# A change to a kernel

A Trainium2 kernel in Tile. Each change is traced through the code before it is run; then its result is given, and at the end why.

## The inputs

From the reference program:

~~~python
D_MODEL = 2048
BATCH = 1
SEQ = 256
DEPTH = 1
N_MEM = 256
D_MIX = D_MODEL
D_CONV = 3 * D_MIX // 8
D_POOL = 3 * D_MIX // 8
D_XATT = D_MIX // 4
CONV_HEAD_DIM = 128
CONV_HEADS = D_CONV // CONV_HEAD_DIM
CONV_WIDTH = 3
POOL_WINDOWS = (2, 4, 8, 16)
POOL_GROUPS = len(POOL_WINDOWS)
POOL_GROUP_DIM = D_POOL // POOL_GROUPS
XATT_HEADS = 4
XATT_HEAD_DIM = D_XATT // XATT_HEADS
D_FF = ((8 * D_MODEL // 3 + 255) // 256) * 256
FFN_CONV_WIDTH = 3
D_IN = 3 * D_CONV + D_POOL + D_XATT
EPS = 1e-6
HEAD_DIM = 128
MIX_WIDTH = D_MODEL
A_HEADS = MIX_WIDTH // (2 * HEAD_DIM)
B_HEADS = MIX_WIDTH // (2 * HEAD_DIM)
A_WIDTH = A_HEADS * HEAD_DIM
B_WIDTH = B_HEADS * HEAD_DIM
DIFF_DIM = HEAD_DIM // 2
IN_WIDTH = 3 * A_WIDTH + 3 * B_WIDTH
DILATED_CONFIGS = ((128, 1), (512, 4), (2048, 16))
ROPE_THETA = 500000.0
ROPE_FRACTION = 4
D_FF_2 = ((-(-8 * D_MODEL // 3) + 255) // 256) * 256
Q_BLOCK = 128
RMS_EPS = 1e-6
SUBLN_EPS = 1e-5
NEG_INF = -1e30
def setup_inputs(seed=0):
    out = dict(first_inputs(seed))
    for name, value in second_inputs(seed + 1).items():
        if name != "x":
            out[name + "_2"] = value
    return out
def setup_inputs(seed=0):
    import zlib
    import numpy as np
    out = dict(_drawn_inputs(seed))
    spreads = {}
    factors = {'g_mem': 8.0,
     'ffn_conv_b': 5.265,
     'norm_attn_2': 2.68,
     'subln_2': 5.867,
     'norm_ffn_2': 4.275,
     'norm_final_2': 2.761}
    for name, (base, spread) in spreads.items():
        noise = np.random.default_rng([zlib.crc32(name.encode()), seed]).standard_normal(out[name].shape)
        drawn = base * np.exp(spread * noise) if base else spread * noise
        out[name] = __import__('jax').numpy.asarray(drawn.astype(out[name].dtype))
    for name, factor in factors.items():
        out[name] = (out[name] * factor).astype(out[name].dtype)
    return out
~~~

## The kernel

This version passes the check below.

~~~python
import math
from contextlib import ExitStack
import numpy as np
import concourse.bass as bass
import concourse.tile as tile
from concourse import mybir
from concourse._compat import with_exitstack
F32 = mybir.dt.float32
F32R = mybir.dt.float32r
I32 = mybir.dt.int32
AF = mybir.ActivationFunctionType
ALU = mybir.AluOpType
AX = mybir.AxisListType
PSUM = bass.MemoryType.PSUM
P = 128
D = 2048
S = 256
KT = D // P
DC = 768
DFF = 5632
FT = DFF // P
PARTS = ((0, 16), (16, 30), (30, 44))
UB = 16
EPS = 1e-6
SUBLN_EPS = 1e-5
WINDOWS = (2, 4, 8, 16)
PAD = 16
POOL_PAIRS = ((0, (0, 1)), (1, (0, 1, 2)), (2, (1, 2)), (3, (3, 4)), (4, (3, 4, 5)), (5, (4, 5)))
LAST_TILES = (12, 18, 13, 19, 14, 20, 15, 21, 16, 22, 23, 17)
GAINS = ("g_mix", "g_mem", "g_ffn", "g_final", "norm_attn_2", "norm_ffn_2", "norm_final_2")
C_CONVW = 16 * len(GAINS)
C_PSCALE = C_CONVW + 18
C_FCW = C_PSCALE + 6
C_FCB = C_FCW + 3 * 2 * FT
C_SUBLN = C_FCB + 2 * FT
NCOL = C_SUBLN + 1
K_IDENT = 0
K_INVK = K_IDENT + P
K_PTBL = K_INVK + 6
K_COSA = K_PTBL + 6 * PAD
K_SINA = K_COSA + S
K_COSB = K_SINA + S
K_SINB = K_COSB + S
K_BIAS = K_SINB + S
NK = K_BIAS + 2 * S
def _rope_table(rot):
    inv = np.float32(500000.0) ** (-np.arange(0, rot, 2, dtype=np.float32) / np.float32(rot))
    ang = inv.astype(np.float32)[:, None] * np.arange(S, dtype=np.float32)[None, :]
    return np.cos(ang), np.sin(ang)
def late_order(ms, ks, late=2):
    ms, ks = list(ms), list(ks)
    if not late:
        return [(m, k) for m in ms for k in ks]
    both = [(m, k) for part in (ks[:-late], ks[-late:]) for m in ms[:2] for k in part]
    return both + [(m, k) for m in ms[2:] for k in ks]
def constants():
    k = np.zeros((P, NK), np.float32)
    k[:, K_IDENT:K_IDENT + P] = np.eye(P, dtype=np.float32)
    for j in range(6):
        for p in range(P):
            w = WINDOWS[(j * P + p) // 192]
            k[p, K_INVK + j] = 1.0 / w
            k[p, K_PTBL + j * PAD:K_PTBL + (j + 1) * PAD] = 1.0 / np.minimum(np.arange(PAD) + 1.0, w)
    c, s = _rope_table(32)
    k[:, K_COSA:K_COSA + S] = 1.0
    k[0:16, K_COSA:K_COSA + S] = c
    k[16:32, K_COSA:K_COSA + S] = c
    k[0:16, K_SINA:K_SINA + S] = -s
    k[16:32, K_SINA:K_SINA + S] = s
    c, s = _rope_table(16)
    k[:, K_COSB:K_COSB + S] = 1.0
    for b in (0, 64):
        k[b:b + 8, K_COSB:K_COSB + S] = c
        k[b + 8:b + 16, K_COSB:K_COSB + S] = c
        k[b:b + 8, K_SINB:K_SINB + S] = -s
        k[b + 8:b + 16, K_SINB:K_SINB + S] = s
    i = np.arange(S)
    d = np.abs(i[:, None] - i[None, :])
    n = (d <= 64).astype(np.float64) + (d % 4 == 0) + (d % 16 == 0)
    bias = np.where(n > 0, np.log(np.maximum(n, 1.0)), -1e30).astype(np.float32)
    k[:, K_BIAS:] = bias.reshape(2, P, S).transpose(1, 0, 2).reshape(P, 2 * S)
    return k
@with_exitstack
def tile_two_blocks(ctx: ExitStack, tc: tile.TileContext, a: dict, out: bass.AP):
    nc = tc.nc
    pool = lambda name, bufs, **kw: ctx.enter_context(tc.tile_pool(name=name, bufs=bufs, **kw))
    cst = pool("cst", 1)
    wraw_p = pool("wraw", 3)
    whi_p = pool("whi", 4)
    wlo_p = pool("wlo", 4)
    big = pool("big", 1)
    t1 = pool("t1", 14)
    qk_p = pool("qk", 6)
    t2 = pool("t2", 4)
    pl_p = pool("pl", 1)
    sm = pool("sm", 4)
    acc_p = pool("acc", 4, space=PSUM)
    s_p = pool("s_ps", 2, space=PSUM)
    m_p = pool("m_ps", 2, space=PSUM)
    kc = cst.tile([P, NK], F32, name="kc")
    vec = cst.tile([P, NCOL], F32, name="vec")
    ones = cst.tile([P, P], F32, name="ones")
    ident = kc[:, K_IDENT:K_IDENT + P]
    X = big.tile([P, KT, S], F32, name="X")
    A = big.tile([P, KT, 2 * S], F32R, name="A")
    def gain(name, kt):
        c = GAINS.index(name) * KT + kt
        return vec[:, c:c + 1]
    def col(c):
        return vec[:, c:c + 1]
    units = []
    posts = {}
    extras = {}
    running = []
    def post(t, fn):
        posts.setdefault(t, []).append(fn)
    def extra(t, fn):
        extras.setdefault(t, []).append(fn)
    def stage(t):
        for g in running[:]:
            if next(g, running) is running:
                running.remove(g)
        for fn in posts.pop(t, ()):
            g = fn()
            if g is not None and next(g, running) is not running:
                running.append(g)
    raws = {}
    halves = {}
    HB = UB * P // 2
    def prefetch(i):
        if i < len(units) and i not in raws:
            src, width, _ = units[i]
            raw = wraw_p.tile([P, UB * P], F32, tag="raw", name=f"raw{i}")
            pieces = 4 if i == 0 else 1
            n = width // pieces
            for q in range(pieces):
                nc.sync.dma_start(raw[:, q * n:(q + 1) * n], src[:, q * n:(q + 1) * n])
            raws[i] = raw
    def split_hi(j):
        i, second = divmod(j, 2)
        c0 = HB * second
        if i >= len(units) or c0 >= units[i][1]:
            return
        n = min(units[i][1] - c0, HB)
        hi = whi_p.tile([P, HB], F32R, tag="hi", name=f"hi{j}")
        nc.scalar.activation(hi[:, :n], raws[i][:, c0:c0 + n], AF.Copy)
        halves[j] = (hi, None)
    def split_lo(j):
        i, second = divmod(j, 2)
        c0 = HB * second
        if i >= len(units) or c0 >= units[i][1]:
            return
        n = min(units[i][1] - c0, HB)
        hi = halves[j][0]
        lo = wlo_p.tile([P, HB], F32R, tag="lo", name=f"lo{j}")
        nc.vector.tensor_tensor(out=lo[:, :n], in0=raws[i][:, c0:c0 + n], in1=hi[:, :n].bitcast(F32), op=ALU.subtract)
        halves[j] = (hi, lo)
    def weights(i, c0, c1):
        j = 2 * i + c0 // HB
        hi, lo = halves[j]
        c = slice(c0 % HB, (c1 - 1) % HB + 1)
        return hi[:, c], lo[:, c]
    def add_unit(src, width, emit):
        units.append((src, width, emit))
        return len(units) - 1
    def ws_units(src, blocks, done, ready=0):
        accs = {}
        for u in range(0, len(blocks), UB):
            part = blocks[u:u + UB]
            def emit(i, q, part=part):
                for b, (m, mov, st, sp) in list(enumerate(part))[4 * q:4 * q + 4]:
                    if st:
                        accs[m] = acc_p.tile([P, 2 * S], F32, tag="acc", name="acc")
                    hi, lo = weights(i, b * P, (b + 1) * P)
                    a, x = accs[m], mov()
                    if not sp:
                        nc.tensor.matmul(a, lhsT=hi, rhs=x, start=st, stop=False)
                    nc.tensor.matmul(a[:, S:], lhsT=lo, rhs=x[:, :S], start=False, stop=False)
                    if sp:
                        nc.tensor.matmul(a, lhsT=hi, rhs=x, start=st, stop=True)
            i = add_unit(src[u // UB], len(part) * P, emit)
            for b, (m, _, _, sp) in enumerate(part):
                if sp:
                    post(max(4 * i + b // 4 + 1, ready), lambda m=m: done(m, accs.pop(m)))
    act_movs = [lambda kt=kt: A[:, kt, :] for kt in range(KT)]
    def full_blocks(ms, movs, late=2):
        n = len(movs)
        return [(m, movs[k], k == 0, k == n - 1) for m, k in late_order(ms, range(n), late)]
    def vs_units(src, act, done, ready=0):
        accs = []
        for g in range(KT // 4):
            def emit(i, b, g=g):
                if g == 0 and b == 0:
                    for _ in range(2):
                        ac = acc_p.tile([P, 512], F32, tag="acc", name="acc")
                        accs.append(ac)
                kt = 4 * g + b
                x = act()[:, kt, :]
                hi, lo = weights(i, b * 512, (b + 1) * 512)
                for t in range(2):
                    xh, xl = x[:, t * P:(t + 1) * P], x[:, S + t * P:S + (t + 1) * P]
                    nc.tensor.matmul(accs[t], lhsT=xh, rhs=hi, start=kt == 0, stop=False)
                    nc.tensor.matmul(accs[t], lhsT=xh, rhs=lo, start=False, stop=False)
                    nc.tensor.matmul(accs[t], lhsT=xl, rhs=hi, start=False, stop=kt == KT - 1)
            i = add_unit(src[g], UB * P, emit)
        for t in range(2):
            post(max(4 * i + 4, ready) + t, lambda t=t: done(t, accs[t]))
    def rsqrt_small(src, n, scale, eps):
        v = sm.tile([P, n], F32, tag=f"rs_v{n}", name="rs_v")
        y = sm.tile([P, n], F32, tag=f"rs_y{n}", name="rs_y")
        t = sm.tile([P, n], F32, tag=f"rs_t{n}", name="rs_t")
        nc.vector.tensor_scalar(out=v, in0=src, scalar1=scale, scalar2=eps, op0=ALU.mult, op1=ALU.add)
        nc.vector.tensor_scalar(out=y.bitcast(I32), in0=v.bitcast(I32), scalar1=-0.5, scalar2=float(0x5F3759DF),
                                op0=ALU.mult, op1=ALU.add)
        for _ in range(3):
            nc.vector.tensor_tensor(out=t, in0=y, in1=y, op=ALU.mult)
            nc.vector.scalar_tensor_tensor(out=t, in0=t, scalar=-0.5, in1=v, op0=ALU.mult, op1=ALU.mult)
            nc.vector.scalar_tensor_tensor(out=y, in0=t, scalar=1.5, in1=y, op0=ALU.add, op1=ALU.mult)
        return y
    class Norm:
        def __init__(self, name, n=KT):
            self.sq = big.tile([P, S], F32, tag="sq", name=f"sq_{name}", bufs=1)
            self.R = big.tile([P, S], F32, tag="R", name=f"R_{name}", bufs=2)
            self.n, self.of = 0, n
        def add(self, x):
            self.n += 1
            if self.n == 1:
                nc.scalar.activation(self.sq, x, AF.Square)
                return
            q = t1.tile([P, S], F32, tag="t", name="sqt")
            nc.scalar.activation(q, x, AF.Square)
            if self.n < self.of:
                nc.gpsimd.tensor_tensor(out=self.sq, in0=self.sq, in1=q, op=ALU.add)
            else:
                self.last = q
        def columns(self, dst):
            for t in range(2):
                x = slice(t * P, (t + 1) * P)
                nc.tensor.matmul(dst[:, t:t + 1], lhsT=self.sq[:, x], rhs=ones[:, 0:1], start=True, stop=False)
                nc.tensor.matmul(dst[:, t:t + 1], lhsT=self.last[:, x], rhs=ones[:, 0:1], start=False, stop=True)
        def sums(self):
            self.ps = m_p.tile([P, 512], F32, tag="m", name="nps")
            self.columns(self.ps)
        def solve(self):
            self.r = rsqrt_small(self.ps[:, 0:2], 2, 1.0 / D, EPS)
            self.dg = t1.tile([P, 2, P], F32, tag="t", name="dg")
            for t in range(2):
                nc.vector.tensor_scalar(out=self.dg[:, t, :], in0=ident, scalar1=self.r[:, t:t + 1], scalar2=None,
                                        op0=ALU.mult)
        def spread(self):
            self.ps2 = m_p.tile([P, 512], F32, tag="m", name="nps2")
            nc.tensor.matmul(self.ps2[:, :S], lhsT=ones, rhs=self.dg.rearrange("p a b -> p (a b)"),
                             start=True, stop=True)
        def keep(self):
            nc.scalar.activation(self.R, self.ps2[:, :S], AF.Copy)
        def at(self, t):
            extra(t + 2, self.sums)
            post(t + 3, self.solve)
            extra(t + 7, self.spread)
            post(t + 8, self.keep)
            return t + 8
    class TwoNorms(Norm):
        def __init__(self, name):
            super().__init__(name)
            self.inner = Norm.__new__(Norm)
            self.inner.sq = big.tile([P, S], F32, tag="sq2", name=f"sq2_{name}", bufs=1)
            self.inner.n, self.inner.of = 0, KT
            self.R1 = self.inner.sq
        def sums(self):
            self.ps = m_p.tile([P, 512], F32, tag="m", name="nps")
            self.columns(self.ps)
            self.inner.columns(self.ps[:, 2:])
        def solve(self):
            r1 = rsqrt_small(self.ps[:, 2:4], 2, 1.0 / D, EPS)
            ms = sm.tile([P, 2], F32, tag="ms", name="ms")
            nc.vector.tensor_tensor(out=ms, in0=self.ps[:, 0:2], in1=r1, op=ALU.mult)
            nc.vector.tensor_tensor(out=ms, in0=ms, in1=r1, op=ALU.mult)
            r2 = rsqrt_small(ms, 2, 1.0 / D, EPS)
            self.r = sm.tile([P, 2], F32, tag="r12", name="r12", bufs=1)
            nc.vector.tensor_tensor(out=self.r, in0=r1, in1=r2, op=ALU.mult)
            self.dg = t2.tile([P, 2, 2, P], F32, tag="t2", name="dg2")
            for n, r in enumerate((self.r, r1)):
                for t in range(2):
                    nc.vector.tensor_scalar(out=self.dg[:, n, t, :], in0=ident, scalar1=r[:, t:t + 1], scalar2=None,
                                            op0=ALU.mult)
        def spread(self):
            self.ps2 = m_p.tile([P, 512], F32, tag="m", name="nps2")
            nc.tensor.matmul(self.ps2, lhsT=ones, rhs=self.dg.rearrange("p n a b -> p (n a b)"), start=True, stop=True)
        def keep(self):
            nc.scalar.activation(self.R, self.ps2[:, :S], AF.Copy)
            nc.scalar.activation(self.R1, self.ps2[:, S:], AF.Copy)
    def put_act(kt, g, x, a):
        hi = a[:, kt, :S]
        nc.vector.tensor_scalar(out=hi, in0=x, scalar1=g, scalar2=None, op0=ALU.mult)
        nc.vector.scalar_tensor_tensor(out=a[:, kt, S:], in0=x, scalar=g, in1=hi.bitcast(F32),
                                       op0=ALU.mult, op1=ALU.subtract)
    def put_pair(hl, src, scale=None):
        h = hl[:, :S]
        if scale is None:
            nc.scalar.activation(h, src, AF.Copy)
            yield
            nc.vector.tensor_tensor(out=hl[:, S:], in0=src, in1=h.bitcast(F32), op=ALU.subtract)
        else:
            nc.scalar.activation(h, src, AF.Copy, scale=scale)
            yield
            nc.vector.scalar_tensor_tensor(out=hl[:, S:], in0=src, scalar=scale, in1=h.bitcast(F32),
                                           op0=ALU.mult, op1=ALU.subtract)
    def whole(acc, dst=None):
        z = t1.tile([P, S], F32, tag="t", name="z")
        nc.scalar.activation(z, acc[:, S:], AF.Copy)
        yield
        nc.vector.tensor_tensor(out=z if dst is None else dst, in0=acc[:, :S], in1=z, op=ALU.add)
        return z if dst is None else dst
    def scaled(acc, R, dst=None):
        z = yield from whole(acc)
        d = z if dst is None else dst
        nc.vector.tensor_tensor(out=d, in0=z, in1=R, op=ALU.mult)
        return d
    def scores(q, k, parts=(slice(0, P),)):
        ps = [s_p.tile([P, 2, S], F32, tag="s", name="s_ps") for _ in parts]
        for t in range(2):
            for c, pp in enumerate(parts):
                nc.tensor.matmul(ps[c][:, t, :], lhsT=q[pp, t * P:(t + 1) * P], rhs=k[pp, :], start=True, stop=True)
        return ps
    def softmax(src, scale, normalise=True):
        mx = sm.tile([P, 2], F32, tag="mx", name="mx")
        nc.vector.tensor_reduce(out=mx, in_=src, op=ALU.max, axis=AX.X, negate=True)
        if scale != 1.0:
            nc.vector.tensor_scalar(out=mx, in0=mx, scalar1=scale, scalar2=None, op0=ALU.mult)
        yield
        p = t2.tile([P, 2, S], F32, tag="t2", name="probs")
        su = sm.tile([P, 2], F32, tag="su", name="su")
        for t in range(2):
            nc.scalar.activation(p[:, t, :], src[:, t, :], AF.Exp, bias=mx[:, t:t + 1], scale=scale,
                                 accum_out=su[:, t:t + 1])
        yield
        rs = sm.tile([P, 2], F32, tag="rsu", name="rsu")
        nc.vector.reciprocal(out=rs, in_=su)
        if normalise:
            for t in range(2):
                nc.scalar.activation(p[:, t, :], p[:, t, :], AF.Copy, scale=rs[:, t:t + 1])
        return p, rs
    def head_times(t0, s0, s1, s2, s3, s4, s5):
        extra(t0, s0)
        post(t0 + 2, s1)
        extra(t0 + 6, s2)
        post(t0 + 8, s3)
        extra(t0 + 9, s4)
        post(t0 + 11, s5)
    def transposed(p):
        ps = m_p.tile([P, 2, S], F32, tag="m", name="pT_ps")
        for j in range(2):
            for t in range(2):
                nc.tensor.transpose(ps[:, j, t * P:(t + 1) * P], p[:, t, j * P:(j + 1) * P], ident)
        return ps
    def kept_t(ps):
        pt = t2.tile([P, 2, S], F32, tag="t2", name="pT")
        nc.scalar.activation(pt, ps, AF.Copy)
        return pt
    stg = big.tile([P, KT + KT * S], F32, tag="stg", name="mem")
    gm = stg[:, :KT]
    mem_t = stg[:, KT:].rearrange("p (k t) -> p k t", k=KT)
    M = big.tile([P, KT, 2 * S], F32R, tag="mix", name="M")
    lam_in = t2.tile([P, 4, 64], F32, tag="t2", name="lam_in")
    def load_mem(k0, k1):
        c = slice(KT + k0 * S if k0 else 0, KT + k1 * S)
        nc.sync.dma_start(stg[:, c], a["mem"][:, c])
    def first_units():
        n = 4 * P
        for i in range(3):
            raws[i] = wraw_p.tile([P, UB * P], F32, tag="raw", name=f"raw{i}")
            for q in range(4):
                load_mem(4 * i + q, 4 * i + q + 1)
                nc.sync.dma_start(raws[i][:, q * n:(q + 1) * n], units[i][0][:, q * n:(q + 1) * n])
        load_mem(12, 16)
        warm = m_p.tile([P, 512], F32, tag="m", name="warm")
        for _ in range(9):
            nc.tensor.matmul(warm[:, :P], lhsT=ones, rhs=ones, start=True, stop=True)
        for j in range(4):
            hi = whi_p.tile([P, HB], F32R, tag="hi", name=f"hi{j}")
            lo = wlo_p.tile([P, HB], F32R, tag="lo", name=f"lo{j}")
            for q in range(2):
                c = slice(q * n, (q + 1) * n)
                r = raws[j // 2][:, (j % 2) * HB + q * n:(j % 2) * HB + (q + 1) * n]
                nc.scalar.activation(hi[:, c], r, AF.Copy)
                mem_act(2 * j + q)
                nc.vector.tensor_tensor(out=lo[:, c], in0=r, in1=hi[:, c].bitcast(F32), op=ALU.subtract)
            halves[j] = (hi, lo)
    def constant_loads():
        nc.sync.dma_start(kc[:, :K_COSA], a["kc"][:, :K_COSA])
        nc.sync.dma_start(vec, a["vec"])
    def x_load(q):
        nc.sync.dma_start(X[:, 4 * q:4 * q + 4, :], a["x"][:, 4 * q:4 * q + 4, :])
    def later_loads():
        nc.sync.dma_start(lam_in.rearrange("p a b -> p (a b)"), a["lam"].partition_broadcast(P))
        nc.sync.dma_start(kc[:, K_COSA:], a["kc"][:, K_COSA:])
    lam = cst.tile([P, 1], F32, name="lam")
    slg = cst.tile([P, 1], F32, name="slg")
    def lambdas():
        pr = t2.tile([P, 2, 64], F32, tag="t2", name="lam_pr")
        li = lam_in.rearrange("p (a b) d -> p a b d", b=2)
        nc.vector.tensor_tensor(out=pr, in0=li[:, :, 0, :], in1=li[:, :, 1, :], op=ALU.mult)
        sl = sm.tile([P, 2], F32, tag="lam_s", name="lam_s", bufs=1)
        nc.vector.tensor_reduce(out=sl, in_=pr, op=ALU.add, axis=AX.X)
        nc.scalar.activation(sl, sl, AF.Exp)
        lam0 = 0.8 - 0.6 * math.exp(-0.3 * 0)
        nc.vector.scalar_tensor_tensor(out=lam, in0=sl[:, 0:1], scalar=lam0, in1=sl[:, 1:2],
                                       op0=ALU.add, op1=ALU.subtract)
        nc.vector.tensor_scalar(out=slg, in0=col(C_SUBLN), scalar1=1.0 - lam0, scalar2=None, op0=ALU.mult)
    n_mem = Norm("mem")
    n_x = Norm("x")
    kqv = {}
    def mem_act(kt):
        put_act(kt, gm[:, kt:kt + 1], mem_t[:, kt, :], M)
    def mem_sq(kt):
        n_mem.add(mem_t[:, kt, :])
    def x_act(kt):
        put_act(kt, gain("g_mix", kt), X[:, kt, :], A)
        n_x.add(X[:, kt, :])
    def new_kqv():
        kqv["t"] = big.tile([P, 12 * S], F32, tag="stg", name="kqv")
    def k_sb(h):
        return kqv["t"][:, h * S:(h + 1) * S]
    def v_sb(t):
        return kqv["t"][:, (4 + 2 * t) * S:(6 + 2 * t) * S]
    def q_sb(h):
        return kqv["t"][:, (8 + h) * S:(9 + h) * S]
    post(1, constant_loads)
    for kt in range(8, KT):
        post((6 if kt < 12 else 10) + kt % 4 // 2, lambda kt=kt: mem_act(kt))
    for kt in range(KT):
        post(4 + kt // 2, lambda kt=kt: mem_sq(kt))
    r_mem = n_mem.at(11)
    post(r_mem, new_kqv)
    mem_mov = [lambda kt=kt: M[:, kt, :] for kt in range(KT)]
    def mem_v_done(t, acc):
        nc.scalar.activation(v_sb(t), acc, AF.Copy, scale=n_mem.r[:, t:t + 1])
    vs_units(a["w_v"], lambda: M, mem_v_done, ready=r_mem)
    ws_units(a["w_k"], full_blocks(range(4), mem_mov), lambda h, acc: scaled(acc, n_mem.R, k_sb(h)), ready=r_mem)
    for q in range(4):
        post(4 * q + 3, lambda q=q: x_load(q))
    post(20, later_loads)
    for kt in range(KT):
        post(14 + kt, lambda kt=kt: x_act(kt))
    post(40, lambdas)
    r_x = n_x.at(29)
    mix = {}
    def new_mix():
        mix["t"] = big.tile([P, KT, 2 * S], F32R, tag="mix", name="mix")
    u_q = len(units)
    assert u_q == 8
    post(4 * u_q, new_mix)
    ws_units(a["w_in"], full_blocks(range(4), act_movs), lambda h, acc: scaled(acc, n_x.R, q_sb(h)), ready=r_x)
    att_scale = 1.0 / math.sqrt(P)
    def xatt_head(h, t0):
        st = {}
        def s0():
            st["s"] = scores(q_sb(h), k_sb(h))[0]
        def s1():
            st["p"], _ = yield from softmax(st["s"], att_scale)
        def s2():
            st["tp"] = transposed(st["p"])
        def s3():
            st["pt"] = kept_t(st["tp"])
        def s4():
            o = m_p.tile([P, 512], F32, tag="m", name="o_ps")
            for j in range(2):
                nc.tensor.matmul(o[:, :S], lhsT=v_sb(j)[:, h * P:(h + 1) * P], rhs=st["pt"][:, j, :],
                                 start=j == 0, stop=j == 1)
            st["o"] = o
        def s5():
            yield from put_pair(mix["t"][:, 12 + h, :], st["o"][:, :S])
        head_times(t0, s0, s1, s2, s3, s4, s5)
    for h in range(4):
        xatt_head(h, 4 * u_q + 12 + 9 * h)
    pooled_hl = {}
    pads = [pl_p.tile([P, PAD + S], F32, name=f"pad{j}") for j in range(3)]
    def clear_pads():
        for t in pads:
            nc.gpsimd.memset(t[:, :PAD], 0.0)
    post(4, clear_pads)
    def pooled(j, acc):
        v, s, o = pads
        lo_w = WINDOWS[(j * P) // 192]
        hi_w = WINDOWS[(j * P + P - 1) // 192]
        yield from scaled(acc, n_x.R, v[:, PAD:])
        yield
        cur, nxt = v, s
        w = 1
        while w < hi_w:
            nc.vector.tensor_tensor(out=nxt[:, PAD:], in0=cur[:, PAD:], in1=cur[:, PAD - w:PAD + S - w], op=ALU.add)
            if lo_w <= w:
                nc.vector.tensor_copy(nxt[0:64, PAD:], cur[0:64, PAD:])
            prev = cur
            cur = nxt
            nxt = o if prev is v else prev
            w *= 2
            if w == 4:
                yield
        sm_t = cur
        yield
        pf = t1.tile([P, S], F32, tag="t", name="pf")
        nc.vector.scalar_tensor_tensor(out=pf, in0=sm_t[:, PAD:], scalar=kc[:, K_INVK + j:K_INVK + j + 1],
                                       in1=v[:, PAD:], op0=ALU.mult, op1=ALU.subtract)
        nc.vector.tensor_tensor(out=pf[:, :PAD], in0=sm_t[:, PAD:2 * PAD],
                                in1=kc[:, K_PTBL + j * PAD:K_PTBL + (j + 1) * PAD], op=ALU.mult)
        nc.vector.tensor_tensor(out=pf[:, :PAD], in0=pf[:, :PAD], in1=v[:, PAD:2 * PAD], op=ALU.subtract)
        pooled_hl[j] = qk_p.tile([P, 2 * S], F32R, tag="qk", name=f"poolHL{j}")
        yield from put_pair(pooled_hl[j], pf)
    ws_units(a["w_in"][4:], full_blocks(range(6), act_movs, 0), pooled, ready=r_x)
    conv = {}
    def conv_z(m, acc):
        i, what = divmod(m, 3)
        z = yield from scaled(acc, n_x.R)
        conv[what] = z
        if what == 1:
            u = conv[0]
            nc.vector.tensor_tensor(out=u, in0=conv[0], in1=z, op=ALU.mult)
            conv["c"] = yield from causal(u, [col(C_CONVW + 3 * i + j) for j in range(3)], None)
        elif what == 2:
            o = t1.tile([P, S], F32, tag="t", name="co")
            nc.vector.tensor_tensor(out=o, in0=conv["c"], in1=z, op=ALU.mult)
            yield from put_pair(mix["t"][:, i, :], o)
    def causal(z, w, b):
        c = t1.tile([P, S], F32, tag="t", name="c")
        if b is None:
            nc.scalar.activation(c, z, AF.Copy, scale=w[2])
        else:
            nc.scalar.activation(c, z, AF.Identity, scale=w[2], bias=b)
        yield
        for s in (1, 2):
            nc.vector.scalar_tensor_tensor(out=c[:, s:], in0=z[:, :S - s], scalar=w[2 - s], in1=c[:, s:],
                                           op0=ALU.mult, op1=ALU.add)
        return c
    ws_units(a["w_in"][10:], full_blocks(range(12), act_movs), conv_z, ready=r_x)
    def pool_out(j, acc):
        z = yield from whole(acc)
        yield from put_pair(mix["t"][:, 6 + j, :], z, scale=col(C_PSCALE + j))
    def conv_or_pool(m, acc):
        return pool_out(m - 18, acc) if m >= 18 else conv_z(m, acc)
    last_blocks = []
    for m in LAST_TILES:
        if m < 18:
            last_blocks += full_blocks([m], act_movs, 0)
        else:
            j, ins = POOL_PAIRS[m - 18]
            last_blocks += [(m, (lambda i=i: pooled_hl[i]), i == ins[0], i == ins[-1]) for i in ins]
    ws_units(a["w_mix"], last_blocks, conv_or_pool, ready=r_x)
    def residual(gname, norm, scaled_to=None):
        def add(dst, m, acc):
            nc.vector.tensor_tensor(out=dst, in0=acc[:, :S], in1=X[:, m, :], op=ALU.add)
            nc.vector.tensor_tensor(out=dst, in0=acc[:, S:], in1=dst, op=ALU.add)
        def twice(m, acc):
            x = t1.tile([P, S], F32, tag="t", name="xr")
            add(x, m, acc)
            nc.vector.tensor_scalar(out=X[:, m, :], in0=x, scalar1=gain("g_final", m), scalar2=None, op0=ALU.mult)
            put_act(m, gain(gname, m), X[:, m, :], A)
            norm.inner.add(x)
            norm.add(X[:, m, :])
        def done(m, acc):
            x = X[:, m, :]
            add(x, m, acc)
            if gname is not None:
                put_act(m, gain(gname, m), x, A)
            if norm is not None:
                norm.add(x)
            if scaled_to is not None:
                nc.vector.tensor_scalar(out=scaled_to()[:, m, :], in0=x, scalar1=gain("norm_final_2", m), scalar2=None,
                                        op0=ALU.mult)
        return twice if isinstance(norm, TwoNorms) else done
    mix_mov = [lambda kt=kt: mix["t"][:, kt, :] for kt in [12, 13, 14, 15] + list(range(6, 12)) + list(range(6))]
    n_f = Norm("ffn")
    ws_units(a["w_out"], full_blocks(range(KT), mix_mov), residual("g_ffn", n_f))
    r_f = n_f.at(4 * len(units))
    hid = {}
    def feed_forward(up, down, gate_val, ready, following):
        u0 = d0 = 0
        for part, (f0, f1) in enumerate(PARTS):
            nt = f1 - f0
            def new_hid():
                hid["t"] = big.tile([P, KT, 2 * S], F32R, tag="mix", name="hid")
            post(max(4 * len(units) + 2, ready), new_hid)
            ws_units(up[u0:], full_blocks(range(2 * f0, 2 * f1), act_movs),
                     lambda m, acc, f0=f0: gate_val(m, acc, f0), ready=ready)
            u0 += 2 * nt
            movs = [lambda k=k: hid["t"][:, k, :] for k in range(nt)]
            last = part == len(PARTS) - 1
            ws_units(down[d0:], full_blocks(range(KT), movs), following if last else residual(None, None))
            d0 += nt
    gv = {}
    def conv_gate(m, acc, f0):
        f, is_val = divmod(m, 2)
        ch = f + FT * is_val
        z = yield from scaled(acc, n_f.R)
        c = yield from causal(z, [col(C_FCW + 3 * ch + j) for j in range(3)], col(C_FCB + ch))
        yield from glu(c, is_val, f - f0)
    def glu(c, is_val, k):
        if not is_val:
            s = t1.tile([P, S], F32, tag="t", name="silu")
            nc.scalar.activation(s, c, AF.Silu)
            gv[k] = s
        else:
            yield
            o = t1.tile([P, S], F32, tag="t", name="hid")
            nc.vector.tensor_tensor(out=o, in0=gv.pop(k), in1=c, op=ALU.mult)
            yield from put_pair(hid["t"][:, k, :], o)
    n_a = TwoNorms("attn")
    feed_forward(a["w_up"], a["w_down"], conv_gate, r_f, residual("norm_attn_2", n_a))
    r_a = n_a.at(4 * len(units))
    vv = {}
    def new_vv():
        vv["t"] = big.tile([P, 2, D], F32, tag="stg", name="vv")
        mix["t"] = big.tile([P, KT, 2 * S], F32R, tag="mix", name="y")
        for c in (K_COSA, K_COSB, K_SINA, K_SINB):
            nc.vector.tensor_tensor(out=kc[:, c:c + S], in0=kc[:, c:c + S], in1=n_a.R, op=ALU.mult)
    def scale_x(kt):
        nc.vector.tensor_tensor(out=X[:, kt, :], in0=X[:, kt, :], in1=n_a.R1, op=ALU.mult)
    post(r_a, new_vv)
    for kt in range(KT):
        post(r_a + 2 + kt, lambda kt=kt: scale_x(kt))
    def keep_v(base):
        def done(t, acc):
            nc.scalar.activation(vv["t"][:, t, base:base + 512], acc, AF.Copy, scale=n_a.r[:, t:t + 1])
        return done
    qk = {}
    def rope(kind):
        np_ = 32 if kind == "a" else P
        cc, ss = (K_COSA, K_SINA) if kind == "a" else (K_COSB, K_SINB)
        half = 16 if kind == "a" else 8
        mask = list(range(32))
        for i in range(half):
            mask[i], mask[i + half] = i + half, i
        def done(m, acc):
            u = yield from whole(acc)
            h, is_k = divmod(m, 2)
            if not is_k:
                qk[kind, h] = qk_p.tile([P, 2, S], F32, tag="qk", name="qk")
            z = qk[kind, h][:, is_k, :]
            w = t1.tile([P, S], F32, tag="t", name="rw")
            nc.vector.stream_shuffle(w[:np_, :], u[:np_, :], mask=mask)
            nc.vector.tensor_tensor(out=z, in0=u, in1=kc[:, cc:cc + S], op=ALU.mult)
            yield
            nc.vector.tensor_tensor(out=w[:np_, :], in0=w[:np_, :], in1=kc[:np_, ss:ss + S], op=ALU.mult)
            nc.vector.tensor_tensor(out=z[:np_, :], in0=z[:np_, :], in1=w[:np_, :], op=ALU.add)
        return done
    def head_a(h, t0):
        st = {}
        def s0():
            st["s"] = scores(qk["a", h][:, 0, :], qk["a", h][:, 1, :])[0]
        def s1():
            b = t2.tile([P, 2, S], F32, tag="t2", name="sb")
            nc.vector.scalar_tensor_tensor(out=b.rearrange("p a b -> p (a b)"), in0=st["s"].rearrange("p a b -> p (a b)"),
                                           scalar=P ** -0.5, in1=kc[:, K_BIAS:], op0=ALU.mult, op1=ALU.add)
            st["p"], _ = yield from softmax(b, 1.0)
        def s2():
            st["tp"] = transposed(st["p"])
        def s3():
            st["pt"] = kept_t(st["tp"])
        def s4():
            o = m_p.tile([P, 512], F32, tag="m", name="o_ps")
            for j in range(2):
                nc.tensor.matmul(o[:, :S], lhsT=vv["t"][:, j, h * P:(h + 1) * P], rhs=st["pt"][:, j, :],
                                 start=j == 0, stop=j == 1)
            st["o"] = o
        def s5():
            yield from put_pair(mix["t"][:, h, :], st["o"][:, :S])
        head_times(t0, s0, s1, s2, s3, s4, s5)
    def head_b(h, t0):
        st = {}
        def s0():
            st["s"] = scores(qk["b", h][:, 0, :], qk["b", h][:, 1, :], (slice(0, 64), slice(64, P)))
        def s1():
            first, second = softmax(st["s"][0], 0.125, False), softmax(st["s"][1], 0.125, False)
            for _ in range(2):
                next(first)
                next(second)
                yield
            (p0, r0), (p1, r1) = [value_of(g) for g in (first, second)]
            rl = sm.tile([P, 2], F32, tag="rl", name="rl")
            nc.vector.tensor_scalar(out=rl, in0=r1, scalar1=lam[:, 0:1], scalar2=None, op0=ALU.mult)
            for t in range(2):
                nc.scalar.activation(p1[:, t, :], p1[:, t, :], AF.Copy, scale=rl[:, t:t + 1])
            yield
            for t in range(2):
                nc.vector.scalar_tensor_tensor(out=p0[:, t, :], in0=p0[:, t, :], scalar=r0[:, t:t + 1],
                                               in1=p1[:, t, :], op0=ALU.mult, op1=ALU.subtract)
            st["p"] = p0
        def s2():
            st["tp"] = transposed(st["p"])
        def s3():
            st["pt"] = kept_t(st["tp"])
        def s4():
            o = m_p.tile([P, 2, P], F32, tag="m", name="o_ps")
            for t in range(2):
                for j in range(2):
                    nc.tensor.matmul(o[:, t, :], lhsT=st["pt"][:, j, t * P:(t + 1) * P],
                                     rhs=vv["t"][:, j, (8 + h) * P:(9 + h) * P], start=j == 0, stop=j == 1)
            st["o"] = o
        def s5():
            y = t1.tile([P, 2, P], F32, tag="t", name="y")
            sq = t1.tile([P, 2, P], F32, tag="t", name="ysq")
            su = sm.tile([P, 2], F32, tag="ysu", name="ysu")
            for t in range(2):
                nc.scalar.activation(sq[:, t, :], st["o"][:, t, :], AF.Square, accum_out=su[:, t:t + 1])
            yield
            r = rsqrt_small(su, 2, 1.0 / P, SUBLN_EPS)
            for t in range(2):
                nc.scalar.activation(y[:, t, :], st["o"][:, t, :], AF.Copy, scale=r[:, t:t + 1])
            st["y"] = y
        def s6():
            yt = m_p.tile([P, 512], F32, tag="m", name="yT_ps")
            for t in range(2):
                nc.tensor.transpose(yt[:, t * P:(t + 1) * P], st["y"][:, t, :], ident)
            st["yt"] = yt
        def s7():
            yield from put_pair(mix["t"][:, 8 + h, :], st["yt"][:, :S], scale=slg)
        head_times(t0, s0, s1, s2, s3, s4, s5)
        extra(t0 + 14, s6)
        post(t0 + 16, s7)
    def value_of(g):
        try:
            next(g)
        except StopIteration as e:
            return e.value
    for c in range(2):
        vs_units(a["w_vb"][4 * c:], lambda: A, keep_v(1024 + 512 * c), ready=r_a)
    t0 = 4 * len(units) + 11
    for h in range(8):
        head_b(h, t0 + 11 * h)
    ws_units(a["w_qkb"], full_blocks(range(16), act_movs), rope("b"))
    for c in range(2):
        vs_units(a["w_va"][4 * c:], lambda: A, keep_v(512 * c))
    t0 = 4 * len(units) + 11
    for h in range(8):
        head_a(h, t0 + 8 * h)
    ws_units(a["w_qka"], full_blocks(range(16), act_movs), rope("a"))
    n_g = Norm("ffn2")
    y_mov = [lambda kt=kt: mix["t"][:, kt, :] for kt in range(KT)]
    ws_units(a["w_out_2"], full_blocks(range(KT), y_mov[8:]), residual(None, None))
    ws_units(a["w_out_2"][8:], full_blocks(range(KT), y_mov[:8]), residual("norm_ffn_2", n_g))
    r_g = n_g.at(4 * len(units))
    def gate_up(m, acc, f0):
        f, is_val = divmod(m, 2)
        z = yield from scaled(acc, n_g.R)
        yield from glu(z, is_val, f - f0)
    n_e = Norm("end")
    end = {}
    def new_end():
        end["t"] = big.tile([P, KT, S], F32, tag="stg", name="end")
    post(4 * len(units), new_end)
    feed_forward(a["w_gu_2"], a["w_down_2"], gate_up, r_g, residual(None, n_e, lambda: end["t"]))
    def finish():
        n_e.sums()
        n_e.solve()
        n_e.spread()
        n_e.keep()
        o = end["t"]
        for engine, k0, k1, R in ((nc.vector, 0, 1, n_e.ps2[:, :S]), (nc.gpsimd, 12, 14, n_e.R), (nc.vector, 1, 3, n_e.R),
                                  (nc.vector, 3, 6, n_e.R), (nc.gpsimd, 14, 16, n_e.R), (nc.vector, 6, 9, n_e.R),
                                  (nc.vector, 9, 12, n_e.R)):
            x = o[:, k0:k1, :]
            engine.tensor_tensor(out=x, in0=x, in1=R.unsqueeze(1).to_broadcast([P, k1 - k0, S]), op=ALU.mult)
            nc.sync.dma_start(out[:, k0:k1, :], x)
    def emit_all():
        nc.vector.memset(ones, 1.0)
        first_units()
        n = len(units)
        for t in range(4 * n):
            i, q = divmod(t, 4)
            if q == 0:
                prefetch(i + 3)
            if q == 2:
                split_hi(2 * i + 4)
            stage(t)
            if q == 0 and i:
                split_lo(2 * i + 2)
                split_hi(2 * i + 3)
            elif q == 1 and i:
                split_lo(2 * i + 3)
            units[i][2](i, q)
            for fn in extras.pop(t, ()):
                fn()
        t = 4 * n
        while posts or extras or running:
            stage(t)
            for fn in extras.pop(t, ()):
                fn()
            t += 1
        finish()
    with tc.manual_schedule():
        emit_all()
def _blocks(w, order):
    k, n = w.shape
    b = w.reshape(k // P, P, n // P, P)
    return b[np.array([r for r, _ in order]), :, np.array([c for _, c in order]), :]
def _units(blocks):
    n = -len(blocks) % UB
    if n:
        blocks = np.concatenate([blocks, np.zeros((n, P, P), blocks.dtype)])
    return np.ascontiguousarray(blocks.reshape(-1, UB, P, P).transpose(0, 2, 1, 3)).reshape(-1, P, UB * P)
def _rows(w):
    return np.ascontiguousarray(w.reshape(KT, P, -1).transpose(1, 0, 2))
def _moving(w):
    n = w.shape[1] // 512
    return np.ascontiguousarray(w.reshape(4, 4, P, n, 512).transpose(3, 0, 2, 1, 4)).reshape(-1, P, 4 * 512)
def _cols(w, cols, rows=None, late=2):
    rows = range(w.shape[0] // P) if rows is None else rows
    return _units(_blocks(w, [(r, c) for c, r in late_order(cols, rows, late)]))
def _layout(i):
    f = {k: np.asarray(v) for k, v in i.items()}
    a = {}
    vec = [f[n].reshape(KT, P).T for n in GAINS]
    vec.append(f["conv_w"][0].reshape(3, 6, P).transpose(2, 1, 0).reshape(P, 18))
    vec.append(f["pool_scale"][0].reshape(6, P).T)
    vec.append(f["ffn_conv_w"][0].reshape(3, 2 * FT, P).transpose(2, 1, 0).reshape(P, 6 * FT))
    vec.append(f["ffn_conv_b"][0].reshape(2 * FT, P).T)
    vec.append(f["subln_2"].reshape(1, P).T)
    a["vec"] = np.ascontiguousarray(np.concatenate(vec, axis=1))
    a["kc"] = constants()
    a["lam"] = np.ascontiguousarray(f["lambda_qk_2"].reshape(256))
    a["x"] = _rows(f["x"][0].T)
    a["mem"] = np.concatenate([f["g_mem"].reshape(KT, P).T, _rows(f["mem"][0].T).reshape(P, -1)], axis=1)
    w_kv = f["w_kv"][0]
    a["w_k"] = _cols(w_kv, range(4))
    a["w_v"] = _moving(w_kv[:, 512:])
    conv = [c + 6 * t for c in range(6) for t in (1, 2, 0)]
    a["w_in"] = np.concatenate([_cols(f["w_in"][0], c, late=late) for c, late in (
        (range(24, 28), 2), (range(18, 24), 0), (conv[:12], 2))])
    pw = np.zeros((DC, DC), np.float32)
    for g in range(4):
        pw[192 * g:192 * g + 192, 192 * g:192 * g + 192] = f["pool_w"][0, g]
    a["w_mix"] = _units(np.concatenate([
        _blocks(f["w_in"][0], [(k, conv[m]) for k in range(KT)]) if m < 18 else
        _blocks(pw, [(i, m - 18) for i in POOL_PAIRS[m - 18][1]]) for m in LAST_TILES]))
    a["w_out"] = _cols(f["w_out"][0], range(KT), [12, 13, 14, 15] + list(range(6, 12)) + list(range(6)))
    def up(w):
        return np.concatenate([_cols(w, [c for t in range(f0, f1) for c in (t, FT + t)]) for f0, f1 in PARTS])
    def down(w):
        return np.concatenate([_cols(w, range(KT), range(f0, f1)) for f0, f1 in PARTS])
    a["w_up"] = up(f["w_up"][0])
    a["w_down"] = down(f["w_down"][0])
    w2 = f["w_in_2"][0]
    a["w_va"] = _moving(w2[:, 2048:3072])
    a["w_qka"] = _cols(w2, [c for h in range(8) for c in (h, 8 + h)])
    a["w_vb"] = _moving(w2[:, 5120:])
    a["w_qkb"] = _cols(w2, [c for h in range(8) for c in (24 + h, 32 + h)])
    a["w_out_2"] = np.concatenate([_cols(f["w_out_2"][0], range(KT), r) for r in (range(8, 16), range(8))])
    a["w_gu_2"] = up(np.concatenate([f["w_gate_2"][0], f["w_up_2"][0]], axis=1))
    a["w_down_2"] = down(f["w_down_2"][0])
    return a
def kernel(**inputs):
    import concourse.bacc as _bacc
    from concourse.bass_utils import run_bass_kernel_spmd as _run
    arrays = _layout(inputs)
    nc = _bacc.Bacc("TRN2", target_bir_lowering=False, num_devices=1)
    aps = {k: nc.dram_tensor(f"in_{k}", v.shape, mybir.dt.from_np(v.dtype), kind="ExternalInput").ap()
           for k, v in arrays.items()}
    out = nc.dram_tensor("out_0", (P, KT, S), F32, kind="ExternalOutput").ap()
    with tile.TileContext(nc) as tc:
        tile_two_blocks(tc, aps, out)
    r = _run(nc, [{f"in_{k}": v for k, v in arrays.items()}], core_ids=[0])
    return np.ascontiguousarray(r.results[0]["out_0"].transpose(2, 1, 0).reshape(1, S, D))
~~~

## The check

Each version is built for the chip and then run in the instruction-level simulator with its race detector on. The run must end, and the outputs must be finite and agree with the reference within bounds. A version can fail by a data race, a semaphore race, a deadlock, NaN or inf, wrong values, a read of memory that it has not written, or a refusal by the build. The simulator fills memory that was never written with NaN and refuses most reads of bytes that still belong to an earlier tile. Tile gives a tile its slot at its first write; tiles of one tag take their slots in the order in which the code first writes them, while other ready work may be reordered; a deadlock over slots is found when the kernel is built.

## Change 1, to the kernel above

~~~diff
--- before.py
+++ after.py
@@ -163,6 +163,12 @@
     def add_unit(src, width, emit):
         units.append((src, width, emit))
         return len(units) - 1
+    def product(acc, hi, lo, x, first, last):
+        if not last:
+            nc.tensor.matmul(acc, lhsT=hi, rhs=x, start=first, stop=False)
+        nc.tensor.matmul(acc[:, S:], lhsT=lo, rhs=x[:, :S], start=False, stop=False)
+        if last:
+            nc.tensor.matmul(acc, lhsT=hi, rhs=x, start=False, stop=True)
     def ws_units(src, blocks, done, ready=0):
         accs = {}
         for u in range(0, len(blocks), UB):
@@ -172,12 +178,7 @@
                     if st:
                         accs[m] = acc_p.tile([P, 2 * S], F32, tag="acc", name="acc")
                     hi, lo = weights(i, b * P, (b + 1) * P)
-                    a, x = accs[m], mov()
-                    if not sp:
-                        nc.tensor.matmul(a, lhsT=hi, rhs=x, start=st, stop=False)
-                    nc.tensor.matmul(a[:, S:], lhsT=lo, rhs=x[:, :S], start=False, stop=False)
-                    if sp:
-                        nc.tensor.matmul(a, lhsT=hi, rhs=x, start=st, stop=True)
+                    product(accs[m], hi, lo, mov(), st, sp)
             i = add_unit(src[u // UB], len(part) * P, emit)
             for b, (m, _, _, sp) in enumerate(part):
                 if sp:
@@ -186,23 +187,25 @@
     def full_blocks(ms, movs, late=2):
         n = len(movs)
         return [(m, movs[k], k == 0, k == n - 1) for m, k in late_order(ms, range(n), late)]
+    def vs_unit(src, act, g, accs):
+        def emit(i, b):
+            if g == 0 and b == 0:
+                for _ in range(2):
+                    ac = acc_p.tile([P, 512], F32, tag="acc", name="acc")
+                    accs.append(ac)
+            kt = 4 * g + b
+            x = act()[:, kt, :]
+            hi, lo = weights(i, b * 512, (b + 1) * 512)
+            for t in range(2):
+                xh, xl = x[:, t * P:(t + 1) * P], x[:, S + t * P:S + (t + 1) * P]
+                nc.tensor.matmul(accs[t], lhsT=xh, rhs=hi, start=kt == 0, stop=False)
+                nc.tensor.matmul(accs[t], lhsT=xh, rhs=lo, start=False, stop=False)
+                nc.tensor.matmul(accs[t], lhsT=xl, rhs=hi, start=False, stop=kt == KT - 1)
+        return add_unit(src, UB * P, emit)
     def vs_units(src, act, done, ready=0):
         accs = []
         for g in range(KT // 4):
-            def emit(i, b, g=g):
-                if g == 0 and b == 0:
-                    for _ in range(2):
-                        ac = acc_p.tile([P, 512], F32, tag="acc", name="acc")
-                        accs.append(ac)
-                kt = 4 * g + b
-                x = act()[:, kt, :]
-                hi, lo = weights(i, b * 512, (b + 1) * 512)
-                for t in range(2):
-                    xh, xl = x[:, t * P:(t + 1) * P], x[:, S + t * P:S + (t + 1) * P]
-                    nc.tensor.matmul(accs[t], lhsT=xh, rhs=hi, start=kt == 0, stop=False)
-                    nc.tensor.matmul(accs[t], lhsT=xh, rhs=lo, start=False, stop=False)
-                    nc.tensor.matmul(accs[t], lhsT=xl, rhs=hi, start=False, stop=kt == KT - 1)
-            i = add_unit(src[g], UB * P, emit)
+            i = vs_unit(src[g], act, g, accs)
         for t in range(2):
             post(max(4 * i + 4, ready) + t, lambda t=t: done(t, accs[t]))
     def rsqrt_small(src, n, scale, eps):
@@ -370,9 +373,9 @@
         for i in range(3):
             raws[i] = wraw_p.tile([P, UB * P], F32, tag="raw", name=f"raw{i}")
             for q in range(4):
-                load_mem(4 * i + q, 4 * i + q + 1)
+                if i != 1:
+                    load_mem(2 * i + q, 2 * i + q + 1)
                 nc.sync.dma_start(raws[i][:, q * n:(q + 1) * n], units[i][0][:, q * n:(q + 1) * n])
-        load_mem(12, 16)
         warm = m_p.tile([P, 512], F32, tag="m", name="warm")
         for _ in range(9):
             nc.tensor.matmul(warm[:, :P], lhsT=ones, rhs=ones, start=True, stop=True)
@@ -383,7 +386,8 @@
                 c = slice(q * n, (q + 1) * n)
                 r = raws[j // 2][:, (j % 2) * HB + q * n:(j % 2) * HB + (q + 1) * n]
                 nc.scalar.activation(hi[:, c], r, AF.Copy)
-                mem_act(2 * j + q)
+                if j < 2:
+                    mem_act(2 * j + q)
                 nc.vector.tensor_tensor(out=lo[:, c], in0=r, in1=hi[:, c].bitcast(F32), op=ALU.subtract)
             halves[j] = (hi, lo)
     def constant_loads():
@@ -426,24 +430,44 @@
     def q_sb(h):
         return kqv["t"][:, (8 + h) * S:(9 + h) * S]
     post(1, constant_loads)
-    for kt in range(8, KT):
-        post((6 if kt < 12 else 10) + kt % 4 // 2, lambda kt=kt: mem_act(kt))
+    post(5, lambda: load_mem(8, 12))
+    post(13, lambda: load_mem(12, 16))
+    for kt in range(4, KT):
+        post(2 + 7 * (kt // 4 - 1) + kt % 4 // 2, lambda kt=kt: mem_act(kt))
     for kt in range(KT):
-        post(4 + kt // 2, lambda kt=kt: mem_sq(kt))
-    r_mem = n_mem.at(11)
+        post(4 + kt, lambda kt=kt: mem_sq(kt))
+    r_mem = n_mem.at(19)
     post(r_mem, new_kqv)
     mem_mov = [lambda kt=kt: M[:, kt, :] for kt in range(KT)]
     def mem_v_done(t, acc):
         nc.scalar.activation(v_sb(t), acc, AF.Copy, scale=n_mem.r[:, t:t + 1])
-    vs_units(a["w_v"], lambda: M, mem_v_done, ready=r_mem)
-    ws_units(a["w_k"], full_blocks(range(4), mem_mov), lambda h, acc: scaled(acc, n_mem.R, k_sb(h)), ready=r_mem)
+    k_accs, v_accs = [], []
+    for g in range(4):
+        vs_unit(a["w_v"][g], lambda: M, g, v_accs)
+        def emit(i, b, g=g):
+            kt = 4 * g + b
+            if kt == 0:
+                for _ in range(2):
+                    ac = acc_p.tile([P, 2 * S], F32, tag="acc", name="acc")
+                    k_accs.append(ac)
+                for _ in range(2):
+                    ac = s_p.tile([P, 2 * S], F32, tag="s", name="acc_s")
+                    k_accs.append(ac)
+            for m in range(4):
+                hi, lo = weights(i, (4 * b + m) * P, (4 * b + m + 1) * P)
+                product(k_accs[m], hi, lo, M[:, kt, :], kt == 0, kt == KT - 1)
+        i = add_unit(a["w_k"][g], UB * P, emit)
+    for t in range(2):
+        post(4 * i + t, lambda t=t: mem_v_done(t, v_accs[t]))
+    for h in range(4):
+        post(4 * i + 4 + h // 2, lambda h=h: scaled(k_accs[h], n_mem.R, k_sb(h)))
     for q in range(4):
-        post(4 * q + 3, lambda q=q: x_load(q))
-    post(20, later_loads)
+        post(4 * q + 9, lambda q=q: x_load(q))
+    post(25, later_loads)
     for kt in range(KT):
-        post(14 + kt, lambda kt=kt: x_act(kt))
+        post(17 + kt, lambda kt=kt: x_act(kt))
     post(40, lambdas)
-    r_x = n_x.at(29)
+    r_x = n_x.at(32)
     mix = {}
     def new_mix():
         mix["t"] = big.tile([P, KT, 2 * S], F32R, tag="mix", name="mix")
@@ -821,7 +845,7 @@
     a["x"] = _rows(f["x"][0].T)
     a["mem"] = np.concatenate([f["g_mem"].reshape(KT, P).T, _rows(f["mem"][0].T).reshape(P, -1)], axis=1)
     w_kv = f["w_kv"][0]
-    a["w_k"] = _cols(w_kv, range(4))
+    a["w_k"] = _units(_blocks(w_kv, [(k, m) for k in range(KT) for m in range(4)]))
     a["w_v"] = _moving(w_kv[:, 512:])
     conv = [c + 6 * t for c in range(6) for t in (1, 2, 0)]
     a["w_in"] = np.concatenate([_cols(f["w_in"][0], c, late=late) for c, late in (
~~~

### Trace

1. The diff, hunk by hunk.
 - `product` is a new helper with up to three matmuls into one accumulator, used by `ws_units`.
 - `vs_unit` is factored out of `vs_units`. It uses the same `acc` tag and shapes.
 - `first_units` loads memory tiles only for i=0 and i=2, through `load_mem(2 * i + q, ...)`. The `load_mem(12, 16)` call goes, and `mem_act` runs only for j<2.
 - Stage times move for memory loads, `mem_act`, `mem_sq`, `n_mem.at(19)`, `x_load`, `later_loads`, `x_act` and `n_x.at(32)`. Tags touched include `stg`, `mix`, `sq`, `R`, `t` and `m`.
 - V and K projections are interleaved in eight units. K takes two `acc` tiles and two `s` tiles.
 - `a["w_k"]` is laid out as (k, m), with m fastest.

2. `product`. For a first block (first=True, last=False) the full-width high matmul has start=True over 512 columns, then the low one adds into `acc[:, S:]`. For a last block the low matmul precedes the high one, now with `start=False` where the code had `start=st`. These differ only if a block is both first and last. `full_blocks` here has n of 8, 14 or 16, and every entry of `POOL_PAIRS` has at least two inputs. The case does not arise, so the helper is equivalent.

3. Does the first `start=True` in K destroy another open group? The Trainium skill's PSUM page says that `first_mm` clears the bits of the bank for the quadrants written. Each accumulator is [P,512] fp32, 2048 bytes, one whole bank. The four K and two V accumulators are separate tiles, so no clear reaches a neighbour.

4. PSUM slots. `acc` has 4: V takes two at t=0 and K two at t=4. `s` has 2: K takes both at t=4. `m` has 2, for `warm` and the norm. The total is 8 banks. V accumulators are read at `post(4 * i + t)` with i=7, so t=28 and 29, after unit 6 ended at t=27. K 0 and 1 are read at t=32, K 2 and 3 at t=33. Unit 8 takes its first `acc` at t=32 and its second at t=35 (block 14). V has freed two by then. The first `scores` is at t=44, after the `s` tiles are read. No shortage appears.

5. K indexing. The host emits `(k, m) for k ... for m`, so unit g block 4b+m is row block 4g+b and column block m. The kernel reads `weights(i, (4 * b + m) * P, ...)` with `kt = 4 * g + b`. For g=2, b=1, m=3: block 7, kt=9, column 3, on both sides. Width is 16*128=2048, and a 128-column slice never crosses HB=1024. This agrees.

6. Memory loads. i=0 loads tiles 0..3 (with `gm`, since k0=0 starts the slice at 0); i=2 loads 4+q, so 4..7. Tiles 8..11 load at t=5 and 12..15 at t=13. `mem_act` 0..3 runs in `first_units`; 4,5 at t=2; 6,7 at t=3; 8,9 at t=9; 10,11 at t=10; 12,13 at t=16; 14,15 at t=17. First uses in units are t=8 (kt 4), t=16 (kt 8) and t=24 (kt 12). `mem_sq(8)` is at t=12 and `mem_sq(12)` at t=16. Every read follows its load in the code, and Tile orders the accesses.

7. X side. `x_load(q)` is at 9, 13, 17, 21, and `x_act(4q)` at 17, 21, 25, 29. `vec` is loaded at t=1. Unit 8 reads A from t=32, and `x_act(15)` is staged at 32 before that unit's emit. `n_x.at(32)` gives sums at 34, solve at 35, spread at 39 and keep at 40. `ready=r_x` is 40, and the first two query heads finish accumulating by t=39. Values are in order.

8. Tag `stg`. `new_kqv` is at r_mem = 27, first written at t=28. The last readers of the memory tile are `mem_act(15)` at 17 and `mem_sq(15)` at 19. Tag `mix`: `new_mix` is at 32, and M's last reader is unit 7, ending at t=31. Both close.

9. Tag `sq`. `self.sq = big.tile([P, S], F32, tag="sq", name=f"sq_{name}", bufs=1)` gives one slot to `n_mem.sq` and `n_x.sq`. Can the second be written while the first is live?
 - `n_mem.sq` is first written at t=4 by `mem_sq(0)`.
 - GpSimd adds into it for kt=1..14, at t=5..18.
 - `mem_sq(15)` at t=19 produces `self.last` on ScalarE.
 - `n_mem.at(19)` puts `sums` at `extra(21)`. Its matmuls read `self.sq[:, x]` and `self.last[:, x]`. This is the last access of `n_mem.sq`.
 - `x_act(0)` is at t=17. `n_x.add` with n=1 issues `nc.scalar.activation(self.sq, x, AF.Square)`, the first write of `n_x.sq`.
 In the old times, `mem_sq` ended at t=11, `sums` came at 13 and `x_act(0)` at 14, so the slot was free first. Now the second tile's first write stands at 17 and the first tile's last read at 21.

10. What does that write wait for? It waits for release of `n_mem.sq`, which needs the t=21 matmuls. Those need `n_mem.last`, written by ScalarE in `mem_sq(15)` at t=19, and the GpSimd add of t=18, which needs the square written by ScalarE in `mem_sq(14)` at t=18. Both ScalarE instructions stand after the blocked `n_x.sq` write. The Trainium skill's PSUM page states that the ScalarE queue is strict FIFO. With ScalarE kept in code order, the cycle is: ScalarE write of `n_x.sq` → release of `n_mem.sq` → TensorE `sums` → ScalarE `mem_sq(15)` → ScalarE write of `n_x.sq`.

11. Can reordering break it? `x_act(1)` writes its square to a `t` tile, and `mem_sq(14)` and `mem_sq(15)` need only that tag, which has 14 slots. If the scheduler moved those squares ahead of the blocked write, the cycle would open. The emission, however, runs under `with tc.manual_schedule():`, and the whole stage table places instructions by hand, which points to code order. The body of `manual_schedule` is not printed, so this remains the open point.

12. Remaining places. Tag `R` has two slots, for `n_mem.R` (written at 27, last read at 33) and `n_x.R` (written at 40). `n_mem.last` is an ordinary `t` slot, read at 21; a few allocations per stage do not wrap 14 slots harmfully. No new operand breaks an engine rule: PSUM is read by ScalarE and VectorE only, and each VectorE instruction in `whole` has one PSUM input.

13. Weighing. The arithmetic, layout and PSUM budget hold. The single-slot `sq` tag does not: its next tile is first written four stages before the earlier tile's last read, with later same-engine work needed for the release. Under code order this is a certain cycle, and it would be found when slots are assigned. The remaining route to a pass is a scheduler that pulls the memory squares forward. The forecast is a deadlock at build.

Verdict before the run: it deadlocks (chance of passing: 14 in 100).

### Result

The version deadlocked.

~~~text
DeadlockException: Deadlock detected!
Tile sq_x_106 (needed by I-428, InstActivation from kernel.py::231) is waiting for a slot of tag 'sq' of pool 'big' (bufs=1); all of that tag's slots are held by sq_mem_104.
Tile raw9_551 (needed by I-552, InstDMACopy from kernel.py::137) is waiting for a slot of tag 'raw' of pool 'wraw' (bufs=3); all of that tag's slots are held by raw6_343, raw7_399, raw8_466.
If the tiles on a line above must be live at the same time, raise bufs= for their tag or give some of them another tag.
  line 883, in kernel: with tile.TileContext(nc) as tc:
~~~

## Trying a fix

Steps 9 and 10 found it: I-428 needs `sq_x_106` while `sq_mem_104` holds the only `sq` slot (bufs=1). `raw9_551` behind `raw6_343`, `raw7_399` and `raw8_466` likely only follows. Both sums must live together; a second slot keeps the new stages.

~~~diff
--- before.py
+++ after.py
@@ -223,5 +223,5 @@
     class Norm:
         def __init__(self, name, n=KT):
-            self.sq = big.tile([P, S], F32, tag="sq", name=f"sq_{name}", bufs=1)
+            self.sq = big.tile([P, S], F32, tag="sq", name=f"sq_{name}", bufs=2)
             self.R = big.tile([P, S], F32, tag="R", name=f"R_{name}", bufs=2)
             self.n, self.of = 0, n
~~~

With two slots, the square of `x_act(0)` at t=17 waits for nothing in the memory norm, so `mem_sq(15)` and `sums` follow in code order. ScalarE then splits `raw6` by t=20, ahead of `raw9` at t=24. The slot adds 1024 bytes per partition; the pools come to about 209,800 of about 212,800 bytes. That total, or a hidden fault in the interleaved units, is the remaining risk, and it looks small. Chance of passing: 90 in 100.

The patched version passed the check.

The run confirms that a second `sq` slot is enough under the check; the patched version was not run on a chip. The patch cures the fault and keeps each new stage of the change. It gives up 1024 bytes per partition. That the `raw9` wait only followed now has support, since it went without an edit of its own. The space total in the forecast is an estimate that the pass does not measure.

## Why change 1 failed

The rule that decides the case is stated under the check: a tile takes its slot at its first write, and tiles of one tag are first written in code order. With one slot and each engine's work kept in code order, the next tile's first write must therefore not need, directly or through other engines, work emitted behind it on its own engine. In the original kernel `mem_sq` ended at stage 11, `sums` stood at 13 and `x_act(0)` at 14, so the slot was free in time.

On a chip. The build stops while the instructions are being ordered, so no program exists and nothing reaches a chip.

The trace in hindsight. The forecast was right, and steps 9 and 10 decided it. The result settles the doubt of step 11: under `manual_schedule` the memory squares were not pulled ahead of the blocked write. That step was an inference from a body not printed.

Step 1 is false: "up to three matmuls"; `product` writes three calls but issues exactly two each time.

Step 4 is false: "K 0 and 1 are read at t=32, K 2 and 3 at t=33" omits the reads after the `yield` in `whole`, at 33 and 34.

Step 12 is false for the same reason: "last read at 33"; the product with `n_mem.R` for heads 2 and 3 stands at 34. Neither correction causes a clash.

To carry over. When a change moves stage times, find for each tag the earlier tile whose slot a new tile must take. Where a use of the earlier tile stands after the new tile's first write, check whether that use depends, directly or through other engines, on work emitted behind that write on the engine that it blocks. If it does, or if the use needs that write or itself stands behind it on that engine, code order gives a deadlock; if none of these holds, the write only waits.
